# A change to a kernel

A Trainium2 kernel in raw Bass. Each change is traced through the code before it is run; then its result is given, and at the end why.

## The inputs

From the reference program:

~~~python
D_MODEL = 1024
BATCH = 1
SEQ = 512
DEPTH = 2
MIX_WIDTH = 2 * D_MODEL
RET_WIDTH = MIX_WIDTH // 4
SSD_WIDTH = MIX_WIDTH // 2
FOX_WIDTH = MIX_WIDTH // 4
RET_HEAD_DIM = 128
RET_HEADS = RET_WIDTH // RET_HEAD_DIM
SSD_HEAD_DIM = 64
SSD_HEADS = SSD_WIDTH // SSD_HEAD_DIM
SSD_GROUPS = 2
SSD_STATE = 128
CONV_K = 4
CONV_DIM = SSD_WIDTH + 2 * SSD_GROUPS * SSD_STATE
FOX_HEAD_DIM = 64
FOX_HEADS = FOX_WIDTH // FOX_HEAD_DIM
CHUNK = 128
Q_BLOCK = 128
ROPE_BASE = 10000.0
EPS = 1e-6
IN_SIZES = (RET_WIDTH, RET_WIDTH, RET_WIDTH, RET_WIDTH,
            CONV_DIM, SSD_HEADS, SSD_WIDTH,
            FOX_WIDTH, FOX_WIDTH, FOX_WIDTH, FOX_WIDTH,
            FOX_HEADS)
N_IN = sum(IN_SIZES)
IN_OFFSETS = tuple(int(v) for v in np.cumsum(IN_SIZES)[:-1])
HEAD_DIM = 64
N_A_LAYERS = DEPTH // 2
N_B_LAYERS = DEPTH - N_A_LAYERS
MEM_LEN = 256
MEM_HEADS = 4
MEM_W = MEM_HEADS * HEAD_DIM
RWKV_HEADS = (D_MODEL - MEM_W) // HEAD_DIM
RWKV_W = RWKV_HEADS * HEAD_DIM
def setup_inputs(seed=0):
    out = dict(first_inputs(seed))
    for name, value in second_inputs(seed + 1).items():
        if name != "x":
            out[name + "_2"] = value
    return out
def setup_inputs(seed=0):
    import zlib
    import numpy as np
    out = dict(_drawn_inputs(seed))
    spreads = {}
    factors = {'norm_g': 4.22,
     'conv_b': 5.12,
     'ssd_norm_g': 6.94,
     'b_forget': 2.754,
     'ffn_pre_norm_2': 4.432,
     'mix_norm_2': 3.249,
     'ffn_post_norm_2': 5.507,
     'mem_norm_2': 8.0,
     'mem_q_norm_2': 8.0,
     'mem_k_norm_2': 8.0,
     'a_w_up_2': 4.86,
     'a_a0_2': 3.374,
     'a_kk_scale_2': 56.28,
     'a_k_a_2': 5.947,
     'a_lnx_g_2': 36.013,
     'a_lnx_b_2': 64.0,
     'b_q_norm_2': 8.0,
     'kv_norm_2': 8.0,
     'kv_k_norm_2': 8.0,
     'rel_bias_2': 13.362}
    for name, (base, spread) in spreads.items():
        noise = np.random.default_rng([zlib.crc32(name.encode()), seed]).standard_normal(out[name].shape)
        drawn = base * np.exp(spread * noise) if base else spread * noise
        out[name] = __import__('jax').numpy.asarray(drawn.astype(out[name].dtype))
    for name, factor in factors.items():
        out[name] = (out[name] * factor).astype(out[name].dtype)
    return out
~~~

## The kernel

This version passes the check below. Parts that the changes do not touch are left out, as marked.

~~~python
from contextlib import ExitStack, contextmanager
import numpy as np
import concourse.bass as bass
from concourse import mybir
F32 = mybir.dt.float32
F32R = mybir.dt.float32r
U32 = mybir.dt.uint32
I32 = mybir.dt.int32
ALU = mybir.AluOpType
ACT = mybir.ActivationFunctionType
AX_X = mybir.AxisListType.X
P = 128
T = 512
NT = T // P
D = 1024
KD = D // P
DEPTH = 2
KC = 8
# ... lines 19 to 33 left out
FF_CHUNKS = (8, 8, KF - 16)
FF_ORDER = (("pairs", 0), ("pairs", 1), ("sum", 0), ("pairs", 2), ("sum", 1), ("sum", 2))
RW = 6
RW_HEADS = 12
NSHIFT = 20
A_TILES = 22
MEM = 256
MEM_HEADS = 4
HD = 64
# ... lines 43 to 48 left out
NEG = -1e30
# ... lines 50 to 59 left out
    at, out = 0, {}
# ... lines 61 to 88 left out
def const_tables():
# ... lines 90 to 92 left out
    parts = {"r_ident": np.eye(P), "r_neg_k": np.where(row <= col, 0.0, NEG),
# ... lines 94 to 118 left out
    at, where, arrays = 0, {}, []
# ... lines 120 to 148 left out
class Signal:
    def __init__(self, handle, total=0):
        self.handle, self.total, self.base = handle, total, total
# ... lines 152 to 154 left out
    def ge(self, n):
        return self.handle, self.base + n
    def so_far(self):
        return self.handle, self.total
class Share:
    def __init__(self, signal, n):
        self.handle, self.start = signal.handle, signal.total
        signal.total += n
    def inc(self, k=1):
        return self.handle, k
    def ge(self, n):
        return self.handle, self.start + n
# ... lines 167 to 190 left out
class Core:
    def __init__(self, nc, ctx, dram):
# ... lines 193 to 202 left out
        self.acc = [ctx.enter_context(nc.psum_tensor(f"acc{s}", [P, T], F32)) for s in range(RING)]
# ... lines 204 to 215 left out
        self.at = at
# ... lines 217 to 219 left out
    def place(self, name, shape, kb, dtype=F32):
        return self.nc.alloc_sbuf_tensor_at(name, shape, dtype, offset=self.at + int(kb * 1024))
    def sb(self, name, shape, dtype=F32, ctx=None):
        return (ctx or self.ctx).enter_context(self.nc.sbuf_tensor(name, shape, dtype))
    def sig(self, name):
        if name not in self.signals:
            if self.spare:
                handle, total = self.spare.pop()
            else:
                handle, total = self.ctx.enter_context(self.nc.semaphore(name)), 0
# ... lines 230 to 237 left out
    def c(self, name, rows=P):
        at, n = CONST[name]
        return self.const[0:rows, at:at + n]
    def r(self, name):
        at, n = CONST[name]
        return self.rounded[:, at:at + n]
    def v(self, name, j=0, rows=P):
        at, _ = VEC[name]
        return self.vec[0:rows, at + j:at + j + 1]
    def vs(self, name):
        at, n = VEC[name]
# ... lines 249 to 282 left out
        tensor, at, k = self.stream[g]
# ... lines 284 to 296 left out
NORM_AT, NORM_LATE = 4.2, 10.0
X_AT, S_AT = -64, -48
class Segment:
    def __init__(self, count, moving, reader, n=T, ready=None, after=None, pause=0.0, late=0.0,
                 banks=None, step=None, release=None):
        self.count, self.moving, self.reader = count, moving, reader
        self.n, self.ready, self.after, self.pause, self.late = n, ready, after, pause, late
        self.banks, self.step, self.release = banks, step, release
class Linear(Stage):
    def __init__(self, core, segments, at=0.0):
        self.core, self.tiles, self.taken, self.starts, self.banks = core, [], [], [], []
# ... lines 308 to 324 left out
        core.piece = g
# ... lines 326 to 347 left out
    def pe(self, pe):
        def matmuls():
            core = self.core
            for s, u, g, k_tiles, start, _, step in self.tiles:
                yield start
                if u == 0 and s.after:
                    pe.wait_ge(*s.after())
# ... lines 355 to 402 left out
        self.core, self.tiles_before = core, tiles_before
# ... lines 404 to 411 left out
class Copies(Reader):
    def __init__(self, body, free=None):
        self.body, self.free_there = body, free
# ... lines 415 to 421 left out
class Scaled(Reader):
    frees = "dve"
    def __init__(self, dst, rstd, ready, made=None):
        self.dst, self.rstd, self.ready, self.made = dst, rstd, ready, made
# ... lines 426 to 431 left out
class Residual(Reader):
    frees = "dve"
    def __init__(self, scale, then=None, after=None, factor=None):
        self.scale, self.then, self.after, self.factor = scale, then, after, factor
# ... lines 436 to 440 left out
        core, x = self.core, self.core.x
        yield end
        for count in self.after(u) if self.after else ():
# ... lines 444 to 466 left out
class NextOperand:
    def __init__(self, core, gains, pairs, square_gains=(None,), squares=None):
        self.core, self.gains, self.pairs, self.square_gains = core, gains, pairs, square_gains
        self.squares = squares or [core.squares[:, 6 + i, :] for i in range(2)]
# ... lines 471 to 475 left out
        core, x = self.core, self.core.x
# ... lines 477 to 484 left out
        core, x = self.core, self.core.x
# ... lines 486 to 491 left out
    def sums(self, pool, j):
        core = self.core
# ... lines 494 to 502 left out
    def ready(self, which=0):
        n = len(self.pairs)
        return lambda k: self.lo.ge(n * k + which + 1)
    def all_summed(self):
        return self.summed.ge(KD * len(self.square_gains))
class Rstd(Stage):
    def __init__(self, core, at, summed, dst, bank=None, in_bank=False):
        self.core, self.start, self.summed, self.dst = core, at, summed, dst
        self.bank = bank or core.aux[0]
        self.src = core.ss[0]
        self.in_bank = in_bank
        self.total = core.share("rstd_total", 0 if in_bank else 1)
        self.rooted, self.inverted, self.spread, self.made = (
            core.share("rstd_" + s, 1) for s in ("root", "inverse", "spread", "made"))
    def pe(self, pe):
        core, bank = self.core, self.bank
        def sums():
# ... lines 520 to 534 left out
        core = self.core
# ... lines 536 to 542 left out
        core = self.core
# ... lines 544 to 551 left out
    def ready(self):
        return self.made.ge(1)
class TwoNorms(Stage):
    def __init__(self, core, at, summed, apply_at):
        self.core, self.start, self.summed, self.apply_at = core, at, summed, apply_at
        self.total, self.rooted, self.step, self.spread, self.made, self.applied = (
            core.share("rstd_" + s, n) for s, n in (("total", 1), ("root", 2), ("step", 5), ("spread", 2), ("made", 2),
                                                    ("applied", KD)))
    def pe(self, pe):
        core = self.core
        def sums():
# ... lines 563 to 580 left out
        core = self.core
# ... lines 582 to 610 left out
        core = self.core
# ... lines 612 to 622 left out
    def ready(self):
        return self.made.ge(2)
class SwiGLU(Reader):
    frees = "dve"
    def __init__(self, ffn, first, h):
        self.ffn, self.first_pair, self.h = ffn, first, h
# ... lines 629 to 660 left out
class Ffn:
    def __init__(self, core, op, ready, rstd, rstd_ready, then=None, last=None, after=None, late=NORM_LATE):
# ... lines 663 to 667 left out
        for kind, c in FF_ORDER:
# ... lines 669 to 673 left out
            else:
                final = c == len(FF_CHUNKS) - 1
                reader = last if final and last else Residual(lambda j: 0.5, then if final else None,
                                                              after if c == 0 else None)
                self.segments.append(Segment(KD, h, reader,
                                             after=lambda n=before + FF_CHUNKS[c]: self.h_lo.ge(n)))
# ... lines 680 to 682 left out
class Startup(Stage):
    def __init__(self, core):
        self.core = core
        self.cond = core.share("cond_ready", 2)
        self.x_loaded = [core.share(f"x_loaded{i}", 16) for i in range(2)]
        self.wrapped, self.sined = core.share("wrapped", 2), core.share("sin_made", 2)
        self.squared = core.share("next_squared", KD)
        self.step, self.rows = core.share("angle_step", 16), core.share("ones_row_made", 1)
        self.summed = core.share("next_summed", 1)
        self.eps_set = core.share("norm_eps_set", 1)
        self.n_tables = 16 * 2
        self.cond_loaded, self.ones, self.vec, self.tables, self.positions = (
            core.share(n + "_loaded", k) for n, k in (("cond", 16), ("ones", 16), ("vec", 16), ("tables", self.n_tables),
                                                     ("positions", 16)))
    def sp(self, sp):
        def loads():
            core = self.core
            yield 0.0
            sp.dma_start(core.cond[:, :], core.dram["c"]).then_inc(*self.cond_loaded.inc(16))
# ... lines 702 to 723 left out
    def act(self, act):
        def work():
# ... lines 726 to 730 left out
            act.activation(core.cond[:, :], core.cond[:, :], ACT.Silu).then_inc(*self.cond.inc())
# ... lines 732 to 742 left out
            act.activation(core.rounded[:, :], core.const[:, 0:N_ROUNDED], ACT.Copy).then_inc(*self.cond.inc())
# ... lines 744 to 752 left out
    def pe(self, pe):
        def sums():
# ... lines 755 to 771 left out
        return (sums(),)
    def dve(self, dve):
# ... lines 774 to 802 left out
        def first_weights():
# ... lines 804 to 812 left out
            yield 34.0
            dve.memset(core.ones_row[:, :], 1.0).then_inc(*self.rows.inc())
            dve.tensor_tensor(core.final_pre[:, :], core.vs("final_g"), core.vs("pre_g0"), ALU.mult
# ... lines 816 to 822 stand in the diff
        self.rows, self.parts = rows, KD // rows
        chunks = n * self.parts
        self.chunks = chunks
        self.landed = [core.share(f"ada_landed{i}", 16 * len(range(i, chunks, m))) for i in range(m)]
        self.stepped = core.share("ada_step", n * KD)
        self.summed, self.made = core.share("ada_summed", n), core.share("ada_made", 2 * n)
    def load(self, eng, c):
        job, part = divmod(c, self.parts)
        l, kind = self.jobs[job]
        first = part * self.rows
        m = len(self.slots)
# ... lines 834 to 836 left out
        if c >= m:
            eng.wait_ge(*self.stepped.ge((c - m + 1) * self.rows))
        eng.dma_start(self.slots[c % m][:, :, :].rearrange("p k n -> p (k n)"),
                      self.core.dram["ada"][l * 3 + kind][:, first * D:(first + self.rows) * D]
                      ).then_inc(*self.landed[c % m].inc(16))
    def loads(self, eng):
        for c in range(self.chunks):
            if self.issuer(c) == eng[0]:
                yield self.start + (c - len(self.slots) + 1) * self.pace if c >= len(self.slots) else self.start
# ... lines 846 to 850 left out
    def dve(self, dve):
        def rows():
            m, core = len(self.slots), self.core
            for c in range(self.chunks):
                yield self.start + c * self.pace
                job, part = divmod(c, self.parts)
                out = self.sums[job % len(self.sums)]
                if c == 0:
                    dve.wait_ge(*self.cond)
                if part == 0 and job >= len(self.sums):
                    dve.wait_ge(*self.summed.ge(job - len(self.sums) + 1))
                dve.wait_ge(*self.landed[c % m].ge(16 * (c // m + 1)))
                for i in range(self.rows):
                    k = part * self.rows + i
                    if k == 0:
                        ins = dve.tensor_scalar(out, self.slots[c % m][:, i, :], core.cond[:, 0:1], None, ALU.mult)
                    else:
                        dve.wait_ge(*self.stepped.ge(job * KD + k))
                        ins = dve.scalar_tensor_tensor(out=out, in0=self.slots[c % m][:, i, :],
                                                       scalar=core.cond[:, k:k + 1], in1=out, op0=ALU.mult,
                                                       op1=ALU.add)
                    ins.then_inc(*self.stepped.inc())
# ... lines 873 to 879 stand in the diff
                dve.tensor_tensor(dst, core.acc[2 + job % 2][:, 0:KD], core.vec[:, b0:b0 + KD], ALU.add
                                  ).then_inc(*self.made.inc())
                dve.wait_ge(*self.made.ge(2 * job + 1))
# ... lines 883 to 888 left out
        return rows(), biased()
    def pe(self, pe):
        def columns():
            core = self.core
            for job in range(len(self.jobs)):
                yield self.start + (job + 1) * self.parts * self.pace + 2.0
                pe.wait_ge(*self.stepped.ge((job + 1) * KD))
# ... lines 896 to 901 stand in the diff
                mm.then_inc(*self.summed.inc())
        return (columns(),)
    def ready(self, jobs=None):
        return self.made.ge(2 * (jobs or len(self.jobs)))
class NormIn(Stage):
    def __init__(self, core, l, rstd_ready, mod_ready, at=0.0, shift_late=0.0):
        self.core, self.l, self.start, self.shift_late = core, l, at, shift_late
        self.rstd_ready, (self.scale_ready, self.shift_ready) = rstd_ready, mod_ready
        self.src, self.hi, self.lo = (core.share("norm_" + s, KD) for s in ("src", "hi", "lo"))
    def dve(self, dve):
        core = self.core
# ... lines 913 to 941 left out
    def ready(self, k):
        return self.lo.ge(k + 1)
def copy_to(buf, lo=0, hi=T, scale=1.0, func=ACT.Copy):
    return lambda act, j, bank: act.activation(at(buf, j, lo, hi), bank, func, scale=scale)
def at(buf, j, lo=0, hi=T):
    return buf[:, j, lo:hi]
class Convolution(Reader):
    def __init__(self, core, l, xbc, sums):
        self.core, self.l, self.xbc, self.sums = core, l, xbc, sums
        self.summed, self.done, self.tap = (core.share("conv_" + s, n) for s, n in (
            ("summed", NXBC), ("done", NXBC), ("tap", 2 * NXBC)))
# ... lines 953 to 956 left out
    def act(self, act, u, bank, end, done):
# ... lines 958 to 963 left out
        act.activation(self.sums[:, u % 2, :], bank, ACT.Identity, scale=self.weight(3, j),
# ... lines 965 to 967 left out
        act.activation(self.xbc[:, j, CONV_K - 1:CONV_K - 1 + T], self.sums[:, u % 2, :], ACT.Silu
                       ).then_inc(*self.done.inc())
    def dve(self, dve, u, bank, end, done):
        j = self.tile(u)
        yield end + 2.4
        sums = self.sums[:, u % 2, :]
        dve.wait_ge(*self.free(u))
        for k in (2, 1, 0):
            if k < 2:
                dve.wait_ge(*self.tap.ge(2 * u + 2 - k))
            ins = dve.scalar_tensor_tensor(out=sums, in0=self.xbc[:, j, k:k + T], scalar=self.weight(k, j),
                                           in1=sums, op0=ALU.mult, op1=ALU.add)
            ins.then_inc(*(self.tap if k else self.summed).inc())
class Ssd(Stage):
    EX, PREP = 3, 17
    CB_AT = [0, T, 2 * T - P, 3 * T - 3 * P]
    def __init__(self, core, l, mixed, spilled):
        self.core, self.l, self.mixed, self.spilled = core, l, mixed, spilled
# ... lines 986 to 994 left out
        self.sums = core.place("conv_sums", [P, 2, T], X_AT + 8)
        self.xdt = core.squares[:, :, :].rearrange("p (b k) t -> p b (k t)", b=NT)
        self.cum = mixed[0:NDTF, 0:4, :]
        self.conv = Convolution(core, l, self.xbc, self.sums)
# ... lines 999 to 1005 left out
        self.made, self.kept = core.share("prep_made", self.PREP), core.share("prep_kept", self.PREP + 1)
# ... lines 1007 to 1011 left out
        core, mixed, banks = self.core, self.mixed, self.core.acc[0:2]
# ... lines 1013 to 1016 left out
    def times(self, linear, first, pace):
        self.t0, self.tx, self.tm, self.pace = (linear.starts[first], linear.starts[first + 1],
                                                linear.starts[first + 3], pace)
        self.first_tile = linear.freed_of(first)
    class SoftIn(Reader):
        def __init__(self, ssd):
            self.ssd = ssd
        def act(self, act, u, bank, end, done):
            s = self.ssd
# ... lines 1026 to 1032 left out
    def act(self, act):
        core, (z, e, lw, d), tiny = self.core, self.w, self.tiny
        def soft():
            yield self.t0 + 4.5
            act.wait_ge(*self.bias_made.ge(1))
            act.activation(tiny[0:NDTF, 1:2], core.v(f"a_log{self.l}", 0, NDTF), ACT.Exp
                           ).then_inc(*self.soft.inc())
            yield self.t0 + 9.0
            act.wait_ge(*self.z_made.ge(1))
            act.activation(e, e, ACT.Exp, scale=-1.0).then_inc(*self.exped.inc())
# ... lines 1043 to 1049 stand in the diff
            for u, (pair, b) in enumerate(self.units):
                n = T - b * P
                for e in range(2):
                    yield self.tm + self.pace * u + 1.0 + 0.7 * e
                    if u >= self.EX and e == 0:
                        act.wait_ge(*self.done.ge(u - self.EX + 1))
                    act.wait_ge(*self.spread.ge(2 * u + e + 1))
                    act.activation(self.ex[u % self.EX][:, e, 0:n], core.aux[2 * (u % 2) + e][:, 0:n], ACT.Exp,
                                   bias=self.ncum[:, b, 2 * pair + e:2 * pair + e + 1]).then_inc(*self.exps.inc())
        def squares():
            for pair in range(8):
                yield self.pair_time(pair) + 3.0
                act.wait_ge(*self.gated.ge(pair + 1))
# ... lines 1063 to 1067 left out
    def dve(self, dve):
        core, (z, e, lw, d), tiny = self.core, self.w, self.tiny
        def soft():
# ... lines 1071 to 1076 left out
            yield self.t0 + 4.5
# ... lines 1078 to 1080 left out
            yield self.t0 + 8.0
# ... lines 1082 to 1084 left out
            yield self.t0 + 8.1
# ... lines 1086 to 1088 left out
            yield self.t0 + 12.0
# ... lines 1090 to 1092 left out
            yield self.t0 + 16.0
# ... lines 1094 to 1097 left out
            yield self.t0 + 20.0
            step(dve.reciprocal(d, d))
            yield self.t0 + 25.0
# ... lines 1101 to 1122 stand in the diff
            dve.tensor_scalar(self.ncum[:, :, :].rearrange("p b c -> p (b c)"),
                              core.aux[0][:, NT * NDTF:2 * NT * NDTF], -1.0, None,
                              ALU.mult).then_inc(*self.kept.inc())
# ... lines 1126 to 1141 left out
        def heads():
            cb, at = self.cb, self.CB_AT
            for u, (pair, b) in enumerate(self.units):
# ... lines 1145 to 1149 left out
                ex = self.ex[u % self.EX][:, :, 0:n]
# ... lines 1151 to 1164 left out
    def pool(self, pool):
        def sums():
# ... lines 1167 to 1175 left out
                    pool.wait_ge(*self.summed.ge(pair))
                    pool.tensor_tensor(core.ss[0][:, :], core.ss[0][:, :], self.out[:, pair, :], ALU.add
                                       ).then_inc(*self.summed.inc())
# ... lines 1179 to 1191 stand in the diff
            for b in range(NT):
                pe.transpose(core.aux[0][:, b * NDTF:(b + 1) * NDTF], z[:, b * P:(b + 1) * P], ident)
                mm = pe.transpose(core.aux[0][:, (NT + b) * NDTF:(NT + b + 1) * NDTF],
# ... lines 1195 to 1227 left out
                              start=True, stop=False)
                    pe.matmul(bank[:, 0:P], core.r("r_ident"), core.r("r_neg_k"), start=False, stop=True
                              ).then_inc(*self.spread.inc())
# ... lines 1231 to 1239 stand in the diff
                for e in range(2):
                    h = 2 * pair + e
                    mm = pe.matmul(core.acc[2 + pair % 2][e * HD:(e + 1) * HD, b * P:T],
                                   self.xdt[:, b, h * SSD_DIM:(h + 1) * SSD_DIM], self.ex[u % self.EX][:, e, 0:T - b * P],
# ... lines 1244 to 1246 left out
class Split(Stage):
    def __init__(self, core, srcs, gain, pair):
        self.core, self.srcs, self.gain, self.pair = core, srcs, gain, pair
        n = len(srcs)
        self.hi, self.lo = core.share("split_tile_hi", n), core.share("split_tile_lo", n)
# ... lines 1252 to 1275 left out
    def ready(self, k):
        return self.lo.ge(k + 1)
class Attention(Stage):
    at, ready = None, ()
    def __init__(self, core, units, banks, probs, probs_t, small):
        self.core, self.units, self.probs, self.probs_t, self.small = core, units, probs, probs_t, small
        self.score_banks, self.turn_banks, self.out_banks = banks
        n = len(units)
        self.scored, self.maxed, self.exped, self.turned, self.copied, self.summed, self.kept, self.inverted = (
            core.share("att_" + s, n) for s in ("scored", "maxed", "exped", "turned", "copied", "summed", "kept",
                                                "inverted"))
# ... lines 1287 to 1293 left out
        core, units, probs = self.core, self.units, self.probs
# ... lines 1295 to 1380 left out
class Turns(Stage):
    def __init__(self, core, name, units, banks, body):
        self.core, self.units, self.banks, self.body = core, units, banks, body
        self.turned, self.taken = core.share(name + "_turned", len(units)), core.share(name + "_taken", len(units))
# ... lines 1385 to 1410 left out
class Fox:
    def __init__(self, core, ssd, mixed, gate_free):
        self.core, self.ssd, self.mixed, self.gate_free = core, ssd, mixed, gate_free
        self.q, self.k = core.place("fox_q", [P, 4, T], X_AT), core.place("fox_k", [P, 4, T], X_AT + 8)
        self.v = core.place("fox_v", [P, 4, T], 16.125)
        self.v_tok = core.place("fox_vtok", [P, NT, T], 8)
        v, v_tok = self.v, self.v_tok
        self.turn_v = Turns(core, "fox_v", [[v[:, j, t * P:(t + 1) * P] for j in range(4)] for t in range(NT)],
                            core.aux[2:4], lambda dve, t, bank: dve.tensor_copy(v_tok[:, t, :], bank[:, :]))
        self.heads = FoxHeads(core, self.q, self.k, v_tok, mixed)
        self.gates = Gates(core, [mixed[:, FOX_T + j, :] for j in range(4)])
    def segments(self, step):
        core, ssd, banks = self.core, self.ssd, self.core.acc[0:2]
        q = Copies(lambda act, j, bank: act.activation(self.q[:, j, :], bank, ACT.Copy, scale=HD ** -0.5),
                   lambda: [ssd.kept.ge(2)])
        k = Copies(copy_to(self.k), lambda: self.gate_free)
        v = Copies(copy_to(self.v), lambda: [ssd.kept.ge(10)])
        gate = Copies(lambda act, j, bank: act.activation(self.mixed[:, FOX_T + j, :], bank, ACT.Copy))
        return [Segment(4, core.op, r, banks=banks, step=step) for r in (q, k, v, gate)]
    def times(self, linear, first, start, pace):
        ssd = self.ssd
        self.turn_v.start, self.turn_v.pace = start, 2.0
        self.turn_v.ready = [ssd.exps.ge(2 * len(ssd.units)), linear.last_freed(first + 2)]
        self.turn_v.free = [ssd.summed.ge(8)]
        self.heads.start, self.heads.pace = start + 9.0, pace
        self.heads.ready = [self.turn_v.done(), ssd.skipped.ge(8)]
        self.end = self.heads.time(len(self.heads.units), 6.0)
        self.gates.start = self.heads.start + 4.0
        self.gates.ready = [linear.last_freed(first + 3)]
# ... lines 1440 to 1444 left out
class FoxHeads(Stage):
    def __init__(self, core, q, k, v_tok, mixed):
        self.core, self.q, self.k, self.v_tok, self.mixed = core, q, k, v_tok, mixed
        self.probs = core.place("fox_probs", [P, 2, 2, T], 76)
        self.probs_t = [core.place(f"fox_probs_t{i}", [P, 2, T], kb) for i, kb in enumerate((26.5, 84))]
        self.small = core.att_small[:, :].rearrange("p (r c) -> p r c", r=2)
        self.units = [(j, t) for j in range(FOX_HEADS // 2) for t in range(NT)]
        n = len(self.units)
        self.scored, self.maxed, self.exped, self.scaled, self.turned, self.copied = (
            core.share("fox_" + s, 2 * n) for s in ("scored", "maxed", "exp", "scaled", "turned", "copied"))
        self.inverted, self.summed, self.joined = (core.share("fox_" + s, k) for s, k in (
            ("inverse", 2 * n), ("summed", n), ("joined", n // NT)))
# ... lines 1457 to 1461 left out
        core = self.core
# ... lines 1463 to 1507 left out
        core = self.core
# ... lines 1509 to 1531 left out
        core, small = self.core, self.small
# ... lines 1533 to 1557 left out
class Gates(Stage):
    def __init__(self, core, tiles):
        self.tiles, self.made = tiles, core.share("gates_made", len(tiles))
# ... lines 1561 to 1568 left out
class Ret(Stage):
    def __init__(self, core, mixed):
        self.core, self.mixed = core, mixed
# ... lines 1572 to 1594 left out
        core, banks = self.core, self.core.acc[0:2]
# ... lines 1596 to 1602 left out
        self.turn_v.start, self.turn_v.pace = start + 8.0, 2.2
        self.turn_v.ready = [self.v_ready, fox.done()]
        self.turn_v.free = [fox.heads.scored.ge(2 * len(fox.heads.units))]
        self.gates.start = start
        self.gates.ready = [linear.last_freed(first + 2)]
        self.pace = 1.7
# ... lines 1609 to 1620 left out
        core, qk = self.core, self.qk
# ... lines 1622 to 1673 left out
    def act(self, act):
        core = self.core
# ... lines 1676 to 1684 left out
        def roots():
            for h in range(RET_HEADS):
# ... lines 1687 to 1689 left out
                act.activation(core.roots[:, columns], core.sums[:, columns], ACT.Sqrt).then_inc(*self.rooted.inc())
# ... lines 1691 to 1703 left out
    def dve(self, dve):
        core, qk = self.core, self.qk
# ... lines 1706 to 1728 left out
        def norm(h):
# ... lines 1730 to 1737 left out
            dve.reciprocal(core.sums[:, columns], core.roots[:, columns]).then_inc(*self.inverted.inc())
# ... lines 1739 to 1746 left out
class Spill(Stage):
    def __init__(self, core, src):
        self.core, self.src = core, src
        self.loaded = core.share("x_back", 16)
# ... lines 1751 to 1757 left out
class Store(Stage):
    def __init__(self, core, dst, freed, at, name, wait):
        self.core, self.dst, self.freed, self.start, self.wait = core, dst, freed, at, wait
        self.stored = core.share(name, 16 * KD)
# ... lines 1762 to 1773 left out
class ShiftedIn(Reader):
    frees = "dve"
    ORDER = (18, 19, *(part * RW + m for m in range(RW) for part in range(3)), 20, 21)
    def __init__(self, core, p, rstd, ready):
        self.p, self.rstd, self.ready = p, rstd, ready
        self.diff = [core.squares[:, 6 + i, :] for i in range(2)]
        self.cleared = core.share("rw_cleared", 1)
        self.diffed, self.shifted = core.share("rw_diffed", NSHIFT), core.share("rw_shifted", NSHIFT)
# ... lines 1782 to 1809 left out
class Rwkv(Stage):
    LEVELS, PAIR = 6, 47.92
# ... lines 1812 to 1822 left out
    def __init__(self, core, shifted):
        self.core, self.shifted = core, shifted
# ... lines 1825 to 1886 left out
        at, edge = self.AT, 6 * self.AT["edge_level"]
# ... lines 1888 to 1938 left out
    def packed(bank, level, which, rows=slice(0, P), n=None):
        b, w, at = 1 << level, HD // 2, which * (T // 4)
# ... lines 1941 to 1974 left out
    def pe(self, pe):
        core = self.core
# ... lines 1977 to 2034 left out
        def inverse(m):
            X, A, below = self.X[m % 2], self.A[m % 2], self.below[m % 2]
            D, C, G, first_banks, next_banks = self.inverse_parts(m)
            block, diagonal = self.block, self.on_diagonal
            rows = (slice(0, HD), slice(HD, P))
# ... lines 2040 to 2164 left out
    def act(self, act):
        core = self.core
# ... lines 2167 to 2209 left out
        def inverse(m):
            _, _, G, first_banks, _ = self.inverse_parts(m)
            for level in range(1, self.LEVELS + 1):
                rows = slice(0, P if level < self.LEVELS else HD)
# ... lines 2214 to 2246 left out
        core, chunk, chunks = self.core, self.chunk, self.chunks
# ... lines 2248 to 2392 left out
    def pool(self, pool):
        core, chunks = self.core, self.chunks
# ... lines 2395 to 2434 left out
        def diagonals(m):
            A, D, blocks = self.A[m % 2], self.inverse_parts(m)[0], self.blocks
# ... lines 2437 to 2447 left out
class HeadNorms(Stage):
    at = None
    def __init__(self, core, name, srcs, bank, square, factor, eps, finish):
        self.core, self.srcs, self.bank, self.square, self.factor = core, srcs, bank, square, factor
        self.eps, self.finish = eps, finish
        n = len(srcs)
        self.squared, self.meaned, self.rooted, self.inverted, self.made = (
            core.share(name + "_" + s, n) for s in ("squared", "mean", "rooted", "inverse", "made"))
# ... lines 2456 to 2497 left out
class MemAttention:
    def __init__(self, core, l, q, out, at, banks, eps):
        k, v = core.mem_k[l], core.mem_v[l]
        self.core, self.l = core, l
# ... lines 2502 to 2528 left out
        self.norm.at = [start + 1.0 + 0.8 * j for j in range(3)]
        self.norm.ready = lambda j: [] if j else free
        self.turn_v.start, self.turn_v.pace = start + 18.0, 2.5
        self.turn_v.ready, self.turn_v.free = [self.norm.done()], values_free
        self.attention.times(max(attend, start + 24.0), 2.9)
        self.attention.ready = [self.norm.done(), self.turn_v.done(), *ready]
        self.attention.turn_ready = self.attention.out_ready = []
        self.end = self.attention.end + 1.0
        self.turn_o.start, self.turn_o.pace = self.end, 2.2
        self.turn_o.ready, self.turn_o.free = [self.attention.kept.ge(len(self.attention.units))], []
    def stages(self):
        return Gain(self), self.norm, self.turn_v, self.attention, self.turn_o
class Gain(Stage):
    def __init__(self, of):
        self.of = of
# ... lines 2544 to 2551 left out
class RelativeBias(Stage):
    def __init__(self, core):
        self.core = core
        self.buckets = core.place("buckets", [P, DIL, NREL], 72)
        self.rows = [core.place(f"rel_rows{i}", [P, NREL], kb)[:, :] for i, kb in enumerate((76.5, 78))]
        self.table = core.place("rel_table", [P, 12], 79.5)
        self.bias = core.place("rel_bias", [P, 12, 2 * P], 56)
        n = DIL * DIL_HEADS
        self.cleared, self.loaded = core.share("rel_cleared", 2), core.share("rel_loaded", 32)
        self.spread, self.kept = core.share("rel_spread", n), core.share("rel_kept", n)
        self.written = [core.share(f"rel_written{i}", 8 * n) for i in range(2)]
        self.read = core.share("rel_read", 16 * n)
    def times(self, start, free, back, back_free):
        self.start, self.free, self.back, self.back_free = start, free, back, back_free
    def sp(self, sp):
        core, skew = self.core, self.core.dram["skew"]
        def out():
# ... lines 2569 to 2573 left out
            for h in range(DIL * DIL_HEADS):
                yield self.start + 8.0 + 4.0 * h
                sp.wait_ge(*self.kept.ge(h + 1))
                sp.dma_start(skew[h], self.rows[h % 2]).then_inc(*self.written[h % 2].inc(16))
# ... lines 2578 to 2598 left out
    def dve(self, dve):
        def work():
# ... lines 2601 to 2605 left out
            for h in range(DIL * DIL_HEADS):
# ... lines 2607 to 2610 left out
                dve.tensor_copy(self.rows[h % 2], self.core.aux[2 + h % 2][:, 0:NREL]).then_inc(*self.kept.inc())
        return (work(),)
    def ready(self):
        return self.read.ge(16 * DIL * DIL_HEADS)
def tokens(ap, g, t):
    return ap[:, t * P:(t + 1) * P] if g == 0 else ap.rearrange("p (a r) -> p r a", r=NT)[:, t, :]
class GroupNorms(Stage):
    def __init__(self, core, name, groups, sums, spread, square, factor, eps, finish):
        self.core, self.groups, self.sums, self.spread, self.square = core, groups, sums, spread, square
        self.factor, self.eps, self.finish = factor, eps, finish
        self.n = sum(len(g) for g in groups)
        self.squared, self.summed, self.spreaded, self.made = (
            core.share(name + "_" + s, self.n) for s in ("squared", "summed", "spread", "made"))
        self.rooted, self.inverted = (core.share(name + "_" + s, len(groups)) for s in ("rooted", "inverse"))
# ... lines 2625 to 2650 left out
    def pe(self, pe):
        core = self.core
        def sums():
# ... lines 2654 to 2686 left out
class PairAttention(Stage):
    def __init__(self, core, name, units, banks, probs, probs_t, small, copier):
        self.core, self.units, self.probs, self.probs_t, self.small = core, units, probs, probs_t, small
        self.score_banks, self.turn_banks, self.out_banks = banks
        self.copier = copier
        n = len(units)
        self.scored, self.maxed, self.exped = (core.share(f"{name}_{s}", 2 * n) for s in ("scored", "maxed", "exped"))
        self.turned, self.copied, self.summed, self.kept, self.inverted = (
            core.share(f"{name}_{s}", n) for s in ("turned", "copied", "summed", "kept", "inverted"))
# ... lines 2696 to 2852 left out
class LateAttention(Stage):
    Q_ORDER = (6, 7, 0, 2, 4, 1, 3, 5)
    def __init__(self, core, bias, eps):
# ... lines 2856 to 3012 left out
    def dve(self, dve):
# ... lines 3014 to 3022 left out
        def mix(j):
# ... lines 3024 to 3034 left out
            sums = [moved[:, :, 2:4], stats[:, j, 1, :, 2:4], stats[:, j, 2, :, 2:4]]
# ... lines 3036 to 3044 left out
            for g in range(DIL):
                ins = dve.tensor_tensor(weight[:, g, :, :], less[:, g, :, :], sums[g], ALU.mult)
# ... lines 3047 to 3081 left out
    def ready(self, k):
        return self.lo.ge(k + 1)
# ... lines 3084 to 3086 left out
A_OUT_ORDER = (0, 1, 2, 3, 4, NSHIFT, NSHIFT + 1, 5)
class MemPrep(Stage):
    PACE = 3.6
    def __init__(self, core, pair, raw, parts):
        self.core, self.pair, self.raw = core, pair, raw
        self.parts, self.r = [x[:, :] for x in parts], parts[3][:, :]
        self.landed = core.share("mem_landed", 16)
        self.hi, self.lo = core.share("mem_hi", DEPTH * KD), core.share("mem_lo", DEPTH * KD)
        self.squared, self.summed = core.share("mem_squared", KD), core.share("mem_summed", KD)
        self.total, self.meaned, self.rooted, self.made = (
            core.share("mem_" + s, 1) for s in ("total", "mean", "root", "rstd"))
    def square(self, j):
        return self.parts[j % 2]
    def sum(self):
        return self.parts[2]
# ... lines 3102 to 3129 left out
    def dve(self, dve):
        def work():
# ... lines 3132 to 3142 left out
            dve.tensor_scalar(self.r, core.aux[3][:, 0:MEM], 1.0 / D, EPS, ALU.mult, ALU.add
# ... lines 3144 to 3148 left out
    def pool(self, pool):
        def sums():
# ... lines 3151 to 3158 left out
        return (sums(),)
# ... lines 3160 to 3166 left out
    def ready(self):
        return self.made.ge(1)
    def operand_ready(self, l, k):
        return self.lo.ge(DEPTH * k + l + 1)
class FirstLayer:
    STEPS = {"fox": 0.98, "ret": 1.15, "out": 1.22}
    def __init__(self, core, l, mixed):
        self.core, self.l, self.mixed = core, l, mixed
        self.ssd = Ssd(core, l, mixed, [])
        self.gate_free = []
        self.fox = Fox(core, self.ssd, mixed, self.gate_free)
        self.ret = Ret(core, mixed)
        pair = (core.place("out_hi", [P, KC, T], S_AT, F32R), core.place("out_lo", [P, KC, T], 16, F32R))
        self.of_ssd = Split(core, [mixed[:, SSD_T + j, :] for j in range(KC)],
                            lambda j: core.v(f"ssd_g{l}", j), core.op)
        self.others = [mixed[:, j, :] for j in (*range(FOX_T, FOX_T + 4), *range(RET_T, RET_T + 4))]
        self.of_others = Split(core, self.others, None, pair)
        self.release = core.share("operand_free", KC - 1)
        self.scaled = core.share("out_scaled", KD)
        self.spill = Spill(core, core.dram["x"] if l == 0 else core.dram["x_mid"])
        self.extra = []
    def segments(self, ready, pause, then):
        core, l, steps = self.core, self.l, self.STEPS
        gate = lambda j: core.mod[:, l, 2 * KD + j:2 * KD + j + 1]
        self.residual = Residual(gate, after=self.before_sum, factor=(core.rstd[:, :], core.ss[1][:, :], self.scaled))
        return (self.ssd.segments(ready, pause) + self.fox.segments(steps["fox"])
                + self.ret.segments(steps["ret"], lambda: [self.ssd.summed.ge(8)], self.release)
# ... lines 3194 to 3199 left out
    def times(self, linear, first):
        core, ssd, fox, ret = self.core, self.ssd, self.fox, self.ret
        fox_at, ret_at, sum_at = (linear.starts[first + i] for i in (3, 7, 10))
        ssd.times(linear, first, (ret_at - fox_at - 2.0) / len(ssd.units))
        end = ssd.pair_time(7) + 5.5
        self.rstd = Rstd(core, end, ssd.summed.ge(8), core.rstd[:, :])
# ... lines 3206 to 3220 left out
    def stages(self):
        return (self.ssd, *self.fox.stages(), *self.ret.stages(), self.of_ssd, self.of_others, self.rstd, self.spill,
                *self.extra)
def program(core):
# ... lines 3225 to 3228 left out
    def ada(name, rows, kbs):
        return [core.place(f"{name}{i}", [P, rows, D], kb) for i, kb in enumerate(kbs)]
    startup = Startup(core)
    rstd0 = Rstd(core, 4.1, startup.summed.ge(1), core.rstd[:, :], in_bank=True)
    now = Modulation(core, [(0, 1), (0, 0)], 2, ada("ada", 2, range(0, 64, 8)),
                     [core.place(f"ada_sum{i}", [P, D], 64 + 4 * i)[:, :] for i in range(2)], startup.cond.ge(1),
# ... lines 3235 to 3242 stand in the diff
    to_pre = NextOperand(core, [lambda j: core.final_pre[:, j:j + 1]], [core.op],
                         square_gains=(None, lambda j: core.v("final_g", j)), squares=squares)
    parts = [[core.place(f"mem_{name}{l}", [P, KC, MEM], kb, F32R) for l, kb in enumerate(kbs)]
             for name, kbs in (("hi", (40, 56)), ("lo", (48, 76)))]
    prep = MemPrep(core, parts, core.place("mem_raw", [P, KD, MEM], 64),
                   [core.place(f"mem_part{i}", [P, MEM], 86 + i) for i in range(4)])
    to_mix = NextOperand(core, [lambda j: core.v("mix_g0", j)], [core.op])
    def keys(i):
        def dst(u):
            return (core.mem_k if u < 2 else core.mem_v)[i][:, u % 2, :]
        return Segment(4, tuple(x[i] for x in parts),
                       Scaled(dst, prep.r, prep.ready), n=MEM, ready=lambda k: prep.operand_ready(i, k))
    segments = layers[0].segments(norm0.ready, 0.0, to_norm)
# ... lines 3256 to 3258 left out
    segments += layers[1].segments(lambda k: norm1.ready(k), 1.0, to_pre)
    third = len(segments)
    ffn = Ffn(core, core.op, lambda k: to_pre.ready()(k), core.ss[1][:, :], lambda: norms.ready(), then=to_mix,
              after=lambda u: [norms.applied.ge(u + 1)], late=13.5)
    segments += ffn.segments
    norm1, kept = NormIn(core, 1, None, (later.ready(), later.ready())), Store(core, core.dram["x_mid"], None, 0.0, "x_kept", False)
# ... lines 3265 to 3282 left out
    segments.append(Segment(KD, out_pair, Residual(lambda j: 1.0, to_post, after=lambda u: () if u else [
# ... lines 3284 to 3300 left out
                            ready=lambda k: to_queries.ready()(k), late=NORM_LATE, banks=core.acc[0:2], step=0.8))
    segments.append(Segment(KD, late.pair, Residual(lambda j: 1.0, to_last), ready=late.ready,
                            banks=[*core.acc[2:4], *core.acc[0:2]], pause=68.0))
# ... lines 3304 to 3310 stand in the diff
    layers[0].times(linear, 0)
    startup.angles_at = later.start + 33 * later.pace + 6.0
    layers[0].before[0:0] = [later.ready()]
# ... lines 3314 to 3318 left out
    layers[1].ssd.spilled.append(kept.done())
    layers[1].ssd.after = [rstd1.made.ge(1)]
    layers[1].ssd.banks_free, layers[1].ssd.sums_free = [], []
    layers[1].times(linear, second)
    layers[1].spill.free.append(kept.done())
    prep.start = linear.starts[between - 1] + 4.5
    prep.free = [layers[0].of_others.lo.ge(KC)]
    prep.raw_free = [layers[0].ret.summed.ge(len(layers[0].ret.units))]
# ... lines 3327 to 3353 left out
    core.run(startup, rstd0, now, norm0, linear, later, *layers[0].stages(), rstd1, norm1, kept,
             *layers[1].stages(), prep, norms, rstd2, x_out, rwkv, *memory.stages(), of_out, spill, post, bias,
             made_keys, queries, *late.stages(), last_norm, stored)
def build(nc, dram):
    with ExitStack() as ctx:
        core = Core(nc, ctx, dram)
        core.cond = core.sb("cond", [P, KD])
# ... lines 3361 to 3363 left out
        core.sums = core.sb("sums", [P, 64])
# ... lines 3365 to 3371 left out
        core.ss_pair = core.sb("square_sums", [P, 2, T])
        core.ss = [core.ss_pair[:, i, :] for i in range(2)]
# ... lines 3374 to 3380 left out
def weight_stream(a):
# ... lines 3382 to 3397 left out
    for l in range(DEPTH):
        w, out = a["w_in"][l], a["w_out"][l]
        n, f = 2048 + 1536, 2048 + 1536 + 16 + 1024
        dtf = np.zeros((D, P), w.dtype)
# ... lines 3402 to 3416 left out
    rows = [j if j < RW else RW + j - NSHIFT for j in A_OUT_ORDER]
    add(np.concatenate([a["a_w_out_2"][0][j * P:(j + 1) * P] for j in rows]))
# ... lines 3419 to 3471 left out
def kernel(**inputs):
# ... lines 3473 to 3479 left out
    ada = a["w_ada"].reshape(DEPTH, KD, P, 3, D).transpose(0, 3, 2, 1, 4)
    arrays = {
        "ada": ada.reshape(DEPTH * 3, P, KD * D),
# ... lines 3483 to 3492 left out
    dram = {n: nc.dram_tensor(f"in_{n}", v.shape, mybir.dt.from_np(v.dtype), kind="ExternalInput").ap()
            for n, v in arrays.items()}
    dram["out"] = nc.dram_tensor("out", (P, KD, T), F32, kind="ExternalOutput").ap()
    dram["skew"] = nc.dram_tensor("skew", (12, P, NREL), F32, kind="Internal").ap()
    dram["x_mid"] = nc.dram_tensor("x_mid", (P, KD, T), F32, kind="Internal").ap()
# ... lines 3498 to 3501 left out
    return np.ascontiguousarray(out.transpose(1, 0, 2).reshape(D, T).T)[None]
~~~

## The check

Each version is built for the chip and then run in the instruction-level simulator with its race detector on. The run must end, and the outputs must be finite and agree with the reference within bounds. A version can fail by a data race, a semaphore race, a deadlock, NaN or inf, wrong values, a read of memory that it has not written, or a refusal by the build. The simulator fills memory that was never written with NaN and refuses most reads of bytes that still belong to an earlier tile. The race detector takes semaphore waits and drains, with what follows from them, as order. Queue order serves between TensorE's matmuls and transposes, except in the row-tile case below; on another engine it does not order a compute instruction's write after an earlier compute instruction's read, whatever the distance. It also counts as data races, when nothing orders them, two engines on one PSUM bank and 32-partition quadrant, reads included; two matmuls from different row tiles of one tiling mode into one bank and quadrant; and two Pool instructions in which different Q7 cores both read or both write the same 16 partitions, the cores being counted from each operand's start partition. A wait on an engine's compute instruction covers its earlier compute instructions. Most reads of SBUF or PSUM bytes last written under another tensor's name are refused, padding included.

## Change 1, to the kernel above

~~~diff
--- before.py
+++ after.py
@@ -816,7 +816,8 @@
                               ).then_inc(*core.dve_order.inc())
         return angles(), first_weights()
 class Modulation(Stage):
-    def __init__(self, core, jobs, rows, slots, sums, cond, at, pace, issuer):
+    def __init__(self, core, jobs, rows, slots, sums, cond, at, pace, issuer, apart=0.0):
+        self.apart = apart
         self.core, self.jobs, self.slots, self.sums, self.cond = core, jobs, slots, sums, cond
         self.start, self.pace, self.issuer, self.free = at, pace, issuer, []
         n, m = len(jobs), len(slots)
@@ -873,7 +874,7 @@
         def biased():
             core = self.core
             for job, (l, kind) in enumerate(self.jobs):
-                yield self.start + (job + 1) * self.parts * self.pace + 2.5
+                yield self.start + (job + 1) * self.parts * self.pace + 2.5 + self.apart * KD
                 b0 = VEC[f"b_ada{l}"][0] + kind * KD
                 dst = core.mod[:, l, kind * KD:(kind + 1) * KD]
                 dve.wait_ge(*self.summed.ge(job + 1))
@@ -896,6 +897,8 @@
                 if job >= 2:
                     pe.wait_ge(*self.made.ge(2 * (job - 2) + 1))
                 for j in range(KD):
+                    if j:
+                        yield self.start + (job + 1) * self.parts * self.pace + 2.0 + self.apart * j
                     mm = pe.matmul(core.acc[2 + job % 2][:, j:j + 1],
                                    self.sums[job % len(self.sums)][:, j * P:(j + 1) * P],
                                    core.c("ones")[:, 0:1], start=True, stop=True)
@@ -1043,7 +1046,7 @@
             yield self.t0 + 13.0
             act.wait_ge(*self.dt_ready.ge(1))
             act.activation(lw, lw, ACT.Ln).then_inc(*self.exped.inc())
-            yield self.t0 + 34.0
+            yield self.t0 + 51.0
             act.wait_ge(*self.cum_made.ge(NT + 1))
             act.activation(core.cum[0:NDTF, :, :], self.cum, ACT.Copy).then_inc(*self.cum_hi.inc())
         def decays():
@@ -1101,22 +1104,23 @@
             step(dve.tensor_tensor(lw, lw, d, ALU.mult))
             step(dve.scalar_tensor_tensor(out=z, in0=z, scalar=0.0, in1=lw, op0=ALU.max, op1=ALU.add))
             step(dve.tensor_scalar(d, z, tiny[0:NDTF, 1:2], None, ALU.mult))
-            yield self.t0 + 29.0
             ones16 = core.ones_row[0:SSD_HEADS, :]
-            for b in range(NT):
+            for b, at in enumerate((32.4, 38.0, 43.6, 43.6)):
+                yield self.t0 + at
                 dve.tensor_tensor_scan(self.cum[0:SSD_HEADS, b, b * P:T], ones16[:, b * P:T],
                                        d[0:SSD_HEADS, b * P:T], 0.0, ALU.mult, ALU.add
                                        ).then_inc(*self.cum_made.inc())
+            yield self.t0 + 49.2
             dve.tensor_tensor_scan(self.cum[DTF_F:DTF_F + FOX_HEADS, 0, :],
                                    core.ones_row[DTF_F:DTF_F + FOX_HEADS, :],
                                    d[DTF_F:DTF_F + FOX_HEADS, :], 0.0, ALU.mult,
                                    ALU.add).then_inc(*self.cum_made.inc())
-            yield self.t0 + 38.0
+            yield self.t0 + 54.8
             dve.wait_ge(*self.cum_hi.ge(1))
             dve.tensor_tensor(core.cum[NDTF:P, :, :], self.cum, core.cum[0:NDTF, :, :].bitcast(F32),
                               ALU.subtract).then_inc(*self.cum_lo.inc())
         def prepared():
-            yield self.t0 + 42.0
+            yield self.t0 + 60.4
             dve.wait_ge(*self.made.ge(1))
             dve.tensor_copy(self.dt_tok[:, :, :].rearrange("p b c -> p (b c)"),
                             core.aux[0][:, 0:NT * NDTF]).then_inc(*self.kept.inc())
@@ -1179,13 +1183,13 @@
         return (sums(),)
     def prep_time(self, k):
         if k < 9:
-            return max(self.t0 + 44.0, self.tx + 34.0) + 1.8 * (k - 1)
-        return max(self.t0 + 60.0, self.tx + 5.6 * (8 + 4 * ((k - 9) // NT)) + 10.0) + 1.8 * ((k - 9) % NT)
+            return max(self.t0 + 61.0, self.tx + 34.0) + 1.8 * (k - 1)
+        return max(self.t0 + 76.0 + 7.2 * ((k - 9) // NT), self.tx + 5.6 * (8 + 4 * ((k - 9) // NT)) + 10.0) + 1.8 * ((k - 9) % NT)
     def pe(self, pe):
         core, (z, e, lw, d) = self.core, self.w
         def prepare():
             ident = core.c("ident", NDTF)[:, 0:NDTF]
-            yield self.t0 + 40.0
+            yield self.t0 + 57.0
             for count in self.after:
                 pe.wait_ge(*count)
             pe.wait_ge(*self.cum_made.ge(NT + 1))
@@ -1231,9 +1235,8 @@
         def heads():
             for u, (pair, b) in enumerate(self.units):
                 yield self.tm + self.pace * u + 4.4
-                if u == 0:
-                    for count in self.banks_free:
-                        pe.wait_ge(*count)
+                if b == 0 and pair < len(self.banks_free):
+                    pe.wait_ge(*self.banks_free[pair])
                 if b == 0 and pair >= 2:
                     pe.wait_ge(*self.skipped.ge(pair - 1))
                 pe.wait_ge(*self.weighted.ge(u + 1))
@@ -3235,8 +3238,8 @@
                      at=1.0, pace=2.0, issuer=lambda c: "act" if c in (0, 1, 2, 4) else "sp")
     norm0 = NormIn(core, 0, rstd0.ready(), (now.ready(1), now.ready()), at=16.2, shift_late=3.4)
     later = Modulation(core, [(0, 2), (1, 0), (1, 1), (1, 2)], 1, ada("late_ada", 1, (-52, 72)),
-                       [core.ss_pair[:, :, :].rearrange("p i t -> p (i t)")], startup.cond.ge(1), at=0.0, pace=2.65,
-                       issuer=lambda c: "act")
+                       [core.ss_pair[:, :, :].rearrange("p i t -> p (i t)")], startup.cond.ge(1), at=0.0, pace=2.85,
+                       issuer=lambda c: "act", apart=0.7)
     layers = [FirstLayer(core, l, mixed) for l in range(DEPTH)]
     squares = [core.place(f"out_square{i}", [P, T], 8 + 2 * i)[:, :] for i in range(4)]
     to_norm = NextOperand(core, [], [], squares=squares)
@@ -3304,7 +3307,7 @@
     segments += Ffn(core, core.op, lambda k: to_last.ready()(k), core.rstd[:, :], lambda: last_norm.ready()).segments
     linear = Linear(core, segments, at=25.0)
     later.start = linear.starts[1] + 20.0
-    layers[0].ssd.after, layers[0].ssd.banks_free = [rstd0.made.ge(1)], [later.made.ge(2 * len(later.jobs))]
+    layers[0].ssd.after, layers[0].ssd.banks_free = [rstd0.made.ge(1)], [later.ready(3), later.ready(4)]
     layers[0].ssd.sums_free = startup.angles_free = [later.made.ge(2 * len(later.jobs))]
     later.free = [norm0.src.ge(KD)]
     layers[0].gate_free.append(later.stepped.ge(len(later.jobs) * KD))
~~~

### Trace

1. The hunks in order.
   - `Modulation` gains `apart`.
   - `biased` moves later by `apart * KD`.
   - `columns` gains a yield before each matmul j ≥ 1, into `acc[2 + job % 2]`.
   - The ACT copy to `core.cum` moves from t0+34 to t0+51.
   - The DVE scans get separate times (32.4, 38.0, 43.6, 43.6, 49.2), the subtract 54.8, the `dt_tok` copy 60.4.
   - `prep_time` and PE `prepare` move later.
   - `heads` waits `banks_free[pair]` at b == 0 instead of the whole list at u == 0.
   - `later` gets pace 2.85 and apart 0.7.
   - `banks_free` becomes `[later.ready(3), later.ready(4)]`.

2. Column banks. Jobs 0 and 2 use `acc[2]`, jobs 1 and 3 use `acc[3]`. `ready(3)` is `made.ge(6)` and `ready(4)` is `made.ge(8)`. Pair 0 writes `acc[2 + pair % 2]` = `acc[2]`, pair 1 writes `acc[3]`. Is a bank taken while `biased` still reads it? Count 6 covers job 2's read of `acc[2]`, count 8 covers job 3's read of `acc[3]`. Later pairs follow in PE order and wait `skipped`. Layer 1 has an empty list, so the index is never taken. The bank hand-over closes.

3. Split columns. The new yield lets other PE work stand between the eight matmuls of one job. Each is `start=True, stop=True` on its own column, so an intervening group in another bank does no harm. The Trainium skill's PSUM page says `first_mm` clears bits and not data, so the earlier columns keep their values. `mm.then_inc(*self.summed.inc())` still follows j = 7, and PE matmuls complete in program order. `made.ge(2 * (job - 2) + 1)` still stands before j = 0. Values close.

4. Scans. The four block scans and the forget scan keep their writes, and `cum_made` still counts NT + 1 = 5. ACT still waits for 5 and the subtract for `cum_hi.ge(1)`. The loop name `at` in `soft` shadows the module function `at` only inside that generator; the visible lines do not call it there. No data order depends on the moved times.

5. The times set each engine's queue order, so the waits need a cycle check. `later.start` = tx + 20, with tx = `starts[1]`. `parts` is 8. With 5.6 per linear tile, as `prep_time` states, and one tile in segment 0, tx is about t0 + 5.6. The scan spacing of 5.6 agrees with that.

6. `sums` for `later` has one buffer, so DVE row c = 8·job waits `summed.ge(job)` for job ≥ 1.
   - Row c = 8: DVE at tx+42.8; PE columns of job 0 at tx+44.8 through tx+49.7.
   - Row c = 16: DVE at tx+65.6; columns of job 1 at tx+67.6 through tx+72.5.
   - Row c = 24: DVE at tx+88.4; columns of job 2 at tx+90.4 through tx+95.3.
   In each window DVE stands still until the eighth column matmul. Before the change the gap was 2.0; now it is 6.9. Any PE work ordered inside the window that needs DVE work queued after the row would close a cycle.

7. First window. PE linear tile u = 8 starts at tx+44.8. Its bank comes from ACT reading tile 6, which needs the convolution buffer of tile 4, whose DVE taps stand at tx+28+2.4 = 30.4, before 42.8. `prepare` stands at t0+57 = tx+51.4, after 49.7, so its wait on the scans (the last at tx+43.6) is behind the window. This window closes.

8. Middle window. `prep_time(k)` for k < 9 is tx+55.4 + 1.8(k−1): k = 6 at 64.4, k = 7 at 66.2, k = 8 at 68.0. For k = 9 it is t0+76 = tx+70.4, and k = 10 is at tx+72.2. So PE pieces 8, 9 and 10 all stand before column j = 7 at 72.5. Each needs a PSUM bank. Does its bank come back from DVE work behind row c = 16?

9. The first `kept` increments are on DVE in `prepared`, and `kept` is one counter; the other increments and PE's waits are in omitted lines. Piece 7 is made at 66.2, so a DVE copy of it stands after 65.6 if it stands later than its matmul. Piece 6's copy stands after 65.6 if it follows its matmul by more than 1.2; piece 0's copy follows by 3.4.
   - With two banks, piece 9 waits for piece 7.
   - With three, piece 9 waits for piece 6.
   - With the four `aux` banks, piece 10 waits for piece 6.
   In each case PE waits for a DVE copy queued behind row c = 16, while row 16 waits for `summed` 2, whose matmul is behind that piece on PE. That is a cycle, provided the omitted lines use such a ring.

10. Did the kernel above have it? With pace 2.65 row 16 was at tx+62.4 and its columns at 64.4. Pieces 9 to 12 stood at 54.8 to 60.2 and the next group at 77.2, so the window was empty of pieces. The change brings pieces into it.

11. Last window and the heads. Pieces 13 to 16 stand at 77.6 to 83.0, clear of 88.4. Segments 1 and 2, about 20 tiles, put tm near tx+112. Pair 0's wait falls near 116, after job 2's last column at 95.3. Pair 1's falls four units further on, after job 3's last column at tx+118.1 if the pace is near 3.8. The angles at `later.start` + 100.05 follow `biased` for job 3 at + 99.3. These close.

12. Weighing. Bank reuse and values close by `made` counts. The exposed place is the DVE row at tx+65.6, waiting for columns now spread across pieces 8 to 10 on PE. A wait cycle there would hold on every schedule; its uncertainty is in the omitted bank waits. Deadlock is the forecast failure, with a pass still substantial.

Verdict before the run: it deadlocks (chance of passing: 45 in 100).

### Result

The version deadlocked.

~~~text
DeadlockException: Deadlock detected!
simulate(): machine quiescent with 17 timeline(s) still parked — deadlock:
  Core 0: DVE waits for PE, PE waits for DVE.
  Core 0: DVE is stuck at I-23369 (EventSemaphore, just before kernel.py:867): ada_summed (Sem142) is 3 and must be >= 4. PE I-1759 (Matmult, kernel.py:902) would add 1, but comes 4 instructions after I-1755, where PE is stuck; 22 more instructions would add to it.
  Core 0: PE is stuck at I-1755 (Matmult, kernel.py:1217): prep_kept (Sem160) is 7 and must be >= 8. DVE I-23372 (TensorCopy, kernel.py:1138) would add 1, but comes 2 instructions after I-23369, where DVE is stuck; 37 more instructions would add to it.
  Core 0: PL is stuck at I-28335 (EventSemaphore, just before kernel.py:1178): ssd_squared (Sem167) is 0 and must be >= 1. ACT I-19320 (Activation, kernel.py:1066) would add 1, but comes 59 instructions after I-19217, where ACT is stuck; 29 more instructions would add to it.
  Core 0: SP is stuck at I-242 (DMACopy, kernel.py:285): split_done (Sem105) is 15 and must be >
~~~

## Trying a fix

Step 9 found this cycle. `ada_summed` at 3 below 4 is DVE row c = 16, since `now` used two counts; `prep_kept` at 7 below 8 is likely piece 10 awaiting piece 6's copy, with four banks. The last column, moved by `apart=0.7` to tx+72.5, must precede piece 10 at tx+72.2.

~~~diff
--- before.py
+++ after.py
@@ -3240,5 +3240,5 @@
     later = Modulation(core, [(0, 2), (1, 0), (1, 1), (1, 2)], 1, ada("late_ada", 1, (-52, 72)),
                        [core.ss_pair[:, :, :].rearrange("p i t -> p (i t)")], startup.cond.ge(1), at=0.0, pace=2.85,
-                       issuer=lambda c: "act", apart=0.7)
+                       issuer=lambda c: "act", apart=0.6)
     layers = [FirstLayer(core, l, mixed) for l in range(DEPTH)]
     squares = [core.place(f"out_square{i}", [P, T], 8 + 2 * i)[:, :] for i in range(4)]
~~~

With 0.6 the last column of job 1 stands at tx+71.8, before piece 10 at tx+72.2, so DVE can pass row 16 and copy piece 6. All column windows only shrink and `biased` still follows its last column; no count or buffer changes. The margin is 0.4 and rests on tx being about t0 + 5.6, which the four instructions between the stuck matmul and the last column support. A later fault hidden by this stop remains possible, but a pass is likelier. Chance of passing: 76 in 100.

The patched version passed the check.

The pass bears out the order: job 1's last column, at tx+71.8, now precedes piece 10. The patch cures the cycle by yield times alone, with a margin of 0.4 if tx is t0 + 5.6, and gives up part of the spreading; it was not run on a chip. "must precede piece 10" is too strong: a second `sums` buffer could serve. "the four instructions between" are three. Four banks was a guess at left-out lines.

## Why change 1 failed

Each queue runs in order, so two queues stop when each waits for work queued behind the other's wait; the code's single `sums` buffer supplies one wait, and PE's wait on `prep_kept`, in a left-out line, the other. Earlier, the eight column matmuls had no yield between them, and no piece fell between row 16 and them. A chip would hang too (not run): the Trainium skill's hang page names unsatisfiable semaphore waits as a cause.

The trace in hindsight. The forecast failure came, by the cycle that steps 6, 8 and 9 describe. Step 9 left three bank rings open. The message rules out piece 8, which seven columns would follow. The patched version rules out piece 9 with three banks: at 70.4 it still stands before the last column at 71.8, so that cycle would have remained. Piece 10 with four banks fits both runs, if it is four instructions. The bank waits and piece copies stay in left-out lines. Step 5's single tile in segment 0 was a guess that neither result contradicts. The failing run stopped before the heads; the patched version ran through them, with the new `banks_free` waits in place, and passed.

To carry over. When a change spreads one engine's work over several queue positions, list what now falls, on the spread engine, before an increment that another engine waits for, and check whether that work needs anything queued behind the waiting instruction.
